# A change to a kernel

A Trainium2 kernel in Tile. Each change is traced through the code before it is run; then its result is given, and at the end why.

## The inputs

From the reference program:

~~~python
D_MODEL = 1024
BATCH = 1
SEQ = 1024
DEPTH = 1
MLA_HEADS = 8
QK_NOPE = 64
QK_ROPE = 32
V_HEAD = 64
Q_LORA = 256
KV_LORA = 128
ROPE_THETA = 10000.0
Q_BLOCK = 128
MLA_WIDTH = MLA_HEADS * V_HEAD
RWKV_HEADS = 8
RWKV_HEAD = 64
RWKV_WIDTH = RWKV_HEADS * RWKV_HEAD
DECAY_LORA = 64
A_LORA = 64
GATE_LORA = 128
GN_EPS = 64e-5
N_BRANCHES = 2
MIX_WIDTH = MLA_WIDTH + RWKV_WIDTH
FFN_HIDDEN = 2816
CONV_WIDTH = 3
NORM_EPS = 1e-6
MLA_COLS = Q_LORA + KV_LORA + QK_ROPE
RWKV_COLS = 3 * RWKV_WIDTH + A_LORA + 2 * DECAY_LORA + 2 * GATE_LORA
GATE_COLS = N_BRANCHES * D_MODEL
IN_COLS = MLA_COLS + RWKV_COLS + GATE_COLS
kernel_name = "hybrid_mla_rwkv7_gated_encoder"
~~~

The reference program's inputs, by name, type and shape:

~~~text
x: float32 [1, 1024, 1024]
positions: int32 [1, 1024]
norm_mix_g: float32 [1, 1024]
w_in: float32 [1, 1024, 4448]
b_gate: float32 [1, 2, 1024]
q_a_norm_g: float32 [1, 256]
kv_a_norm_g: float32 [1, 128]
w_uq: float32 [1, 256, 768]
w_ukv: float32 [1, 128, 1024]
qn_norm_g: float32 [1, 64]
qr_norm_g: float32 [1, 32]
kn_norm_g: float32 [1, 64]
kr_norm_g: float32 [1, 32]
shift_mu: float32 [1, 2, 1984]
w0: float32 [1, 2, 512]
w2: float32 [1, 2, 64, 512]
a0: float32 [1, 512]
a2: float32 [1, 64, 512]
g2: float32 [1, 2, 128, 512]
k_k: float32 [1, 512]
k_a: float32 [1, 512]
r_k: float32 [1, 8, 64]
ln_x_g: float32 [1, 512]
ln_x_b: float32 [1, 512]
w_o: float32 [1, 1024, 1024]
w_merge: float32 [1, 1024, 1024]
norm_ffn_g: float32 [1, 1024]
w_ffn_gate: float32 [1, 1024, 2816]
w_ffn_up: float32 [1, 1024, 2816]
ffn_conv_w: float32 [1, 3, 2816]
ffn_conv_b: float32 [1, 2816]
w_ffn_down: float32 [1, 2816, 1024]
~~~

## The kernel

This version passes the check below. Parts that the changes do not touch are left out, as marked.

~~~python
import math
from contextlib import ExitStack
import numpy as np
import concourse.bass as bass
import concourse.tile as tile
from concourse import mybir
from concourse._compat import with_exitstack
F32 = mybir.dt.float32
R = mybir.dt.float32r
I32 = mybir.dt.int32
AF = mybir.ActivationFunctionType
ALU = mybir.AluOpType
AX_X = mybir.AxisListType.X
PSUM = bass.MemoryType.PSUM
DRAM = bass.MemoryType.DRAM
D = 1024
T = 1024
FFN = 2816
NF = FFN // 128
NCH = 16
C = 64
NPAIR = 4
DECAY = math.exp(-0.5)
GN_EPS = 64e-5
EPS = 1e-6
GROUPS = ((0, 6), (6, 12), (12, 17), (17, 22))
C_ID, C_B64, C_ONE, C_CTR, C_B16, C_MF, C_TI = 0, 128, 256, 384, 512, 640, 768
C_FREQ = 1280
C_EPS = 1281
C_GNE = 1282
C_KKB = 1283
NCONST = 1284
KK_SHIFT = 22
SC_BUFS = 2
NG_A = 8
# ... lines 36 to 45 stand in the diff
    ("gmix", 8), ("bgate", 16), ("mp", 16), ("mn", 16), ("gqa", 2), ("gkva", 1), ("gqn", 1), ("gkn", 1),
    ("gq1", 1), ("gq2", 1), ("gkr", 1), ("w0f", 4), ("w0b", 4), ("a0", 4), ("kk", 4), ("ka", 4), ("rk", 4),
    ("lng", 4), ("lnb", 4), ("gffn", 8), ("cw0", NF), ("cw1", NF), ("cw2", NF), ("cb", NF),
)
VOFF = {}
_o = 0
for _n, _w in VSPEC:
    VOFF[_n] = _o
    _o += _w
NVEC = _o
T_CQ, T_CKV, T_L1, T_L2, T_GF, T_GB, T_RKV, T_GATE = 0, 2, 3, 4, 5, 6, 7, 19
NT_IN = 35
@with_exitstack
def block_kernel(ctx: ExitStack, tc: tile.TileContext, a):
    nc = tc.nc
    V, S, G = nc.vector, nc.scalar, nc.gpsimd
    mult, add, sub = ALU.mult, ALU.add, ALU.subtract
    H = (slice(0, 64), slice(64, 128))
    NOSYNC = mybir.DependencyInfo(mybir.DependencyClass.NoSync, mybir.DependencyReason.DATA)
    def pool(name, bufs=1, side="left", space=bass.MemoryType.SB):
        return tc.tile_pool(name=name, bufs=bufs, side=side, space=space, reuse_waits="tile")
    def psum(name, bufs=1, side="left"):
        return tc.tile_pool(name=name, bufs=bufs, side=side, space=PSUM, reuse_waits="tile")
    cp = ctx.enter_context(pool("cp"))
    dr = ctx.enter_context(tc.tile_pool(name="dr", bufs=1, space=DRAM))
    SETS = {AF.Exp: "natural_log_exp_and_others", AF.Ln: "natural_log_exp_and_others", AF.Sigmoid: "sigmoid_and_others",
            AF.Tanh: "sigmoid_and_others", AF.Sin: "trig_and_small", AF.Silu: "silu_and_others"}
    cur = {"set": None, "load": None, "group": []}
    def act(out, in_, func, **kw):
        name = SETS.get(func)
        if name is None:
            return S.activation(out, in_, func, **kw)
        if name != cur["set"]:
            ld = S.preload_act_table_set(name)
            for g in cur["group"]:
                tc.add_manual_dep(ld.ins, g.ins.name, NOSYNC, reason="table set order")
            if cur["load"] is not None and not cur["group"]:
                tc.add_manual_dep(ld.ins, cur["load"].ins.name, NOSYNC, reason="table set order")
            cur.update(set=name, load=ld, group=[])
        i = S.activation(out, in_, func, **kw)
        tc.add_manual_dep(i.ins, cur["load"].ins.name, NOSYNC, reason="table set order")
        cur["group"].append(i)
        return i
# ... lines 89 to 92 left out
    ident = cst[:, C_ID:C_ID + 128]
    b64 = cst[:, C_B64:C_B64 + 128]
    ones = cst[:, C_ONE:C_ONE + 128]
    ctr = cst[:, C_CTR:C_CTR + 128]
# ... lines 97 to 100 left out
    def vc(name, i=0, rows=slice(0, 128)):
        o = VOFF[name] + i
        return vec[rows, o:o + 1]
    def dt(name, shape):
        return dr.tile(shape, F32, name=name)
    d_gate = [dt(f"d_gate{j}", [128, T]) for j in range(16)]
    d_gl = [dt(f"d_gl{d}", [128, T]) for d in range(2)]
    d_rw = {q: [dt(f"d_{q}{p}", [128, T]) for p in range(NPAIR)]
            for q in ("r", "k", "v", "kk", "nb", "s0", "s1", "bo")}
    d_qh = [dt(f"d_qh{h}", [96, T]) for h in range(8)]
    d_ql = [dt(f"d_ql{h}", [96, T]) for h in range(8)]
# ... lines 112 to 119 left out
    def halves(n=T):
        return [slice(i, i + 512) for i in range(0, n, 512)]
    def split(x, hi, lo, eng=None):
        S.copy(hi, x)
        (eng or G).tensor_tensor(out=lo, in0=x, in1=hi.bitcast(F32), op=sub)
    wpool = {}
    def wload(src, n, tag="w"):
        wp = wpool[0]
        raw = wp.tile([128, n], F32, tag="wraw", name=f"{tag}raw")
        nc.sync.dma_start(raw, src)
        hi = wp.tile([128, n], R, tag="whi", name=f"{tag}hi")
        lo = wp.tile([128, n], R, tag="wlo", name=f"{tag}lo")
        split(raw, hi, lo)
        return hi, lo
    def mm3(ps, wh, wl, xs, first=True, last=True):
        n = len(xs)
        for k, (xh, xl) in enumerate(xs):
            ws = slice(k * 128, (k + 1) * 128)
            for hs in halves():
                nc.tensor.matmul(ps[:, hs], wh[:, ws], xh[:, hs], start=(first and k == 0), stop=False)
                nc.tensor.matmul(ps[:, hs], wh[:, ws], xl[:, hs], start=False, stop=False)
            for hs in halves():
                nc.tensor.matmul(ps[:, hs], wl[:, ws], xh[:, hs], start=False, stop=(last and k == n - 1))
    def mm32(ps, w, x, first=True, last=True):
        for hs in halves():
            nc.tensor.matmul(ps[:, hs], w, x[:, hs], start=first, stop=last)
    def rsqrt_(out, ss, scale, bias):
        act(out, ss, AF.Ln, scale=scale, bias=bias)
        act(out, out, AF.Exp, scale=-0.5)
    scb_ = ExitStack()
    cbp = scb_.enter_context(pool("cbp"))
    smask = cbp.tile([128, 512], F32, name="smask")
    G.memset(smask, 1.0)
    G.memset(smask.rearrange("p (c t) -> p c t", t=C)[:, :, 0:1], 0.0)
    TTt = [cbp.tile([128, NCH, C], F32, name=f"TT{d}") for d in range(2)]
    for d in range(2):
        G.memset(TTt[d], 0.0)
    saR = ExitStack()
    psA = saR.enter_context(psum("psA", 2, "right"))
    hp = saR.enter_context(pool("hp", side="right"))
    hh = hp.tile([128, 8, T], R, name="hh")
    hl = hp.tile([128, 8, T], R, name="hl")
    wpool[0] = saR.enter_context(pool("wpa", 2, side="right"))
# ... lines 163 to 165 left out
    psm = saL.enter_context(psum("psm", 2))
    def mid():
        return psm.tile([128, T], F32, tag="m2", name="m2")
    with pool("xp") as xp:
        xt = xp.tile([128, 8, T], F32, name="xt")
        ss = mid()
        for k in range(8):
            nc.sync.dma_start(xt[:, k, :], a["xT"][k * 128:(k + 1) * 128, :])
            sq = xp.tile([128, T], F32, tag="xsq", name="xsq", bufs=2)
            S.activation(sq, xt[:, k, :], AF.Square)
# ... lines 176 to 183 left out
    ap_ = saL.enter_context(pool("ap"))
    tp = saL.enter_context(pool("tp", 3))
    c0 = ap_.tile([128, 16], F32, name="c0")
    om, on = VOFF["mp"], VOFF["mn"]
    V.tensor_tensor(out=c0, in0=vec[:, om:om + 16], in1=vec[:, on:on + 16], op=add)
    V.tensor_scalar(c0, c0, -1.0, 1.0, op0=mult, op1=add)
    ka1 = ap_.tile([128, 4], F32, name="ka1")
    oka = VOFF["ka"]
    V.tensor_scalar(ka1, vec[:, oka:oka + 4], -1.0, 1.0, op0=mult, op1=add)
    gqs = ap_.tile([128, 3], F32, name="gqs")
    for i, n in enumerate(("gqn", "gq1", "gq2")):
        V.tensor_scalar(gqs[:, i:i + 1], vc(n), 1.0 / math.sqrt(96.0), None, op0=mult)
    def tt(n, bufs=None, tag="tp"):
# ... lines 197 to 199 left out
        ps = big()
        mm3(ps, wh, wl, hx)
        return ps
    def shift(ps, i, out):
        S.activation(out, ps, AF.Identity, scale=c0[:, i:i + 1])
        V.scalar_tensor_tensor(out=out[:, 1:], in0=ps[:, :-1], scalar=vc("mp", i), in1=out[:, 1:], op0=mult, op1=add)
        V.scalar_tensor_tensor(out=out[:, :-1], in0=ps[:, 1:], scalar=vc("mn", i), in1=out[:, :-1], op0=mult, op1=add)
    def normed(tiles, wts, gains, n, outs):
        ssq = mid()
        for i, t in enumerate(tiles):
            sq = tt("sq")
            S.activation(sq, t, AF.Square)
# ... lines 212 to 218 left out
    def rotary_tables():
        posi = tp.tile([128, T], I32, tag="tp", name="posi")
        nc.sync.dma_start(posi, a["pos"].to_broadcast([128, T]))
# ... lines 222 to 225 left out
        for dst, off, fin in ((sinT, 0.0, 0.0), (cosT, 0.25, 0.5 * math.pi)):
            kq = tt("kq")
            V.tensor_scalar(kq, ang, 1.0 / (2 * math.pi), off, op0=mult, op1=add)
            V.tensor_scalar(kq, kq, magic, -magic, op0=add, op1=add)
            src = ang
            rest = 2 * math.pi
            for bits in (8, 8, 8, 24):
                if bits == 24:
                    cc = float(np.float32(rest))
                else:
                    m, e = math.frexp(rest)
                    cc = math.ldexp(math.floor(m * 2 ** bits), e - bits)
                rest -= cc
                V.scalar_tensor_tensor(out=dst, in0=kq, scalar=-cc, in1=src, op0=mult, op1=add)
                src = dst
            pi_ = 3.1415925
            if fin:
                V.tensor_scalar(dst, dst, fin, pi_, op0=add, op1=ALU.min)
                V.tensor_scalar(dst, dst, -pi_, None, op0=ALU.max)
            else:
                V.tensor_scalar(dst, dst, pi_, -pi_, op0=ALU.min, op1=ALU.max)
# ... lines 247 to 250 left out
        ps = inproj(T_CQ + i)
# ... lines 252 to 254 left out
    ps = inproj(T_CKV)
    ckv = tt("ckv", bufs=3, tag="cq")
    S.copy(ckv, ps)
# ... lines 258 to 264 left out
    cqh = ap_.tile([128, 2, T], R, name="cqh")
    cql = ap_.tile([128, 2, T], R, name="cql")
# ... lines 267 to 269 left out
    ckh = ap_.tile([128, T], R, name="ckh")
    ckl = ap_.tile([128, T], R, name="ckl")
    split(ckv, ckh, ckl, V)
    def key_rope():
        kro = slice(64, 128)
        sq = tt("sqk")
        S.activation(sq[kro, :], l2[kro, :], AF.Square)
        ssq = mid()
        for hs in halves():
# ... lines 279 to 282 left out
        V.scalar_tensor_tensor(out=kr[kro, :], in0=l2[kro, :], scalar=vc("gkr", 0, kro), in1=rs[kro, :], op0=mult, op1=mult)
        A_, B_ = slice(64, 96), slice(96, 128)
        ka, kb = tt("ka", 2, "hi"), tt("kb", 2, "lo")
        V.tensor_tensor(out=ka[A_, :], in0=kr[A_, :], in1=cosT[A_, :], op=mult)
        V.tensor_tensor(out=kb[A_, :], in0=kr[B_, :], in1=sinT[B_, :], op=mult)
        V.tensor_tensor(out=ka[A_, :], in0=ka[A_, :], in1=kb[A_, :], op=sub)
        V.tensor_tensor(out=ka[B_, :], in0=kr[B_, :], in1=cosT[B_, :], op=mult)
        V.tensor_tensor(out=kb[B_, :], in0=kr[A_, :], in1=sinT[A_, :], op=mult)
        V.tensor_tensor(out=ka[B_, :], in0=ka[B_, :], in1=kb[B_, :], op=add)
        krh = tp.tile([128, T], R, tag="tp", name="krh")
        krl = tp.tile([128, T], R, tag="tp", name="krl")
        split(ka[kro, :], krh[kro, :], krl[kro, :], V)
        for dst, src in ((d_krh, krh), (d_krl, krl)):
            nc.sync.dma_start(dst[0:16, :], src[64:80, :].bitcast(F32))
            nc.sync.dma_start(dst[16:32, :], src[96:112, :].bitcast(F32))
# ... lines 298 to 302 left out
    def hilo(x):
        hi = tp.tile([128, T], R, tag="hi", name="hi", bufs=2)
        lo = tp.tile([128, T], R, tag="lo", name="lo", bufs=2)
# ... lines 306 to 310 left out
        ps = mid()
# ... lines 312 to 315 left out
        ps = mid()
        mm3(ps, wh, wl, [(ckh, ckl)])
        return ps
    def mla_nope(j):
        for up, g, dh, dl in ((up_q, gqs[:, 0:1], d_qh, d_ql), (up_k, vc("gkn"), d_kh, d_kl)):
# ... lines 321 to 324 left out
            for dst, src in ((dh, hi), (dl, lo)):
                for i in range(2):
                    nc.sync.dma_start(dst[2 * j + i][0:64, :], src[64 * i:64 * i + 64, :].bitcast(F32))
    def mla_rope():
        qs = []
        for i in range(2):
            ps = up_q(4 + i)
            q = tt("q1", 3, "cq")
            S.copy(q, ps)
            qs.append(q)
        normed(qs, b16, [gqs[:, 1:2], gqs[:, 2:3]], 32.0, qs)
        q1, q2 = qs
        for half, (x, y, op) in enumerate(((q1, q2, sub), (q2, q1, add))):
            o, t = tt("o"), tt("t")
            V.tensor_tensor(out=o, in0=x, in1=cosT, op=mult)
            G.tensor_tensor(out=t, in0=y, in1=sinT, op=mult)
            V.tensor_tensor(out=o, in0=o, in1=t, op=op)
            hi, lo = hilo(o)
            for dst, src in ((d_qh, hi), (d_ql, lo)):
                for h in range(8):
                    nc.sync.dma_start(dst[h][64 + 16 * half:80 + 16 * half, :], src[16 * h:16 * h + 16, :].bitcast(F32))
    def mla_v():
        wh, wl = wload(a["w_uv"], 512)
        for kt in range(0, 8, 2):
            ps = mid()
            for j in range(2):
                ks = slice((kt + j) * 128, (kt + j + 1) * 128)
                o = ps[:, j * 512:(j + 1) * 512]
                nc.tensor.matmul(o, ckh[:, ks], wh, start=True, stop=False)
                nc.tensor.matmul(o, ckl[:, ks], wh, start=False, stop=False)
                nc.tensor.matmul(o, ckh[:, ks], wl, start=False, stop=True)
            hi = tp.tile([128, T], R, tag="hi", name="vhi", bufs=2)
            lo = tp.tile([128, T], R, tag="lo", name="vlo", bufs=2)
            S.copy(hi, ps)
            V.tensor_tensor(out=lo, in0=ps, in1=hi.bitcast(F32), op=sub)
            for dst, src in ((d_vh, hi), (d_vl, lo)):
                for j in range(2):
                    nc.sync.dma_start(dst[:, :, kt + j, :].rearrange("a p c -> p a c"),
                                      src[:, j * 512:(j + 1) * 512].bitcast(F32).rearrange("p (a c) -> p a c", a=4))
    def rw_in(p):
        rt, kt, vt = tt("rt", 1, "rt"), tt("kt", 1, "kt"), tt("vt", 1, "vt")
        shift(inproj(T_RKV + 3 * p), 4 + p, rt)
        nc.sync.dma_start(d_rw["r"][p], rt)
        shift(inproj(T_RKV + 3 * p + 1), 8 + p, kt)
        shift(inproj(T_RKV + 3 * p + 2), 12 + p, vt)
        nc.sync.dma_start(d_rw["v"][p], vt)
        return rt, kt, vt
    def rw_prep(p, rt, kt, vt):
        cs = slice(p * 128, (p + 1) * 128)
        at = tt("at", 1, "at")
        for dst, wt, src, bias, key in (
            (at, a2w[0:64, cs], l1[0:64, :], vc("a0", p), None),
            (None, a2w[64:128, cs], l1[64:128, :], vc("w0f", p), "s0"),
            (None, w2b[:, cs], l2[0:64, :], vc("w0b", p), "s1"),
        ):
            ps = mid()
            mm32(ps, wt, src)
            if dst is None:
                dst = tt("sg")
            act(dst, ps, AF.Sigmoid, bias=bias)
            if key:
                nc.sync.dma_start(d_rw[key][p], dst)
        sq = tt("sq")
        S.activation(sq, kt, AF.Square, scale=vc("kk", p))
# ... lines 389 to 392 left out
        act(nr, nr, AF.Ln, scale=float(2.0 ** KK_SHIFT))
        act(nr, nr, AF.Exp, scale=-0.5, bias=kkb)
        kk = tt("kk")
        V.scalar_tensor_tensor(out=kk, in0=kt, scalar=vc("kk", p), in1=nr, op0=mult, op1=mult)
        nc.sync.dma_start(d_rw["kk"][p], kk)
        nb = tt("nb")
        V.scalar_tensor_tensor(out=nb, in0=at, scalar=-1.0, in1=kk, op0=mult, op1=mult)
        nc.sync.dma_start(d_rw["nb"][p], nb)
        kf = tt("kf")
        S.activation(kf, at, AF.Identity, scale=vc("ka", p), bias=ka1[:, p:p + 1])
        G.tensor_tensor(out=kf, in0=kf, in1=kt, op=mult)
        nc.sync.dma_start(d_rw["k"][p], kf)
        rk = tt("rk")
        V.scalar_tensor_tensor(out=rk, in0=rt, scalar=vc("rk", p), in1=kf, op0=mult, op1=mult)
# ... lines 407 to 409 left out
        V.tensor_tensor(out=bo, in0=bs, in1=vt, op=mult)
        nc.sync.dma_start(d_rw["bo"][p], bo)
    def gates_gen(j, gp):
        wh, wl = wload(a["w_in"][T_GATE + j], 1024)
        ps = big()
        for k in range(8):
            mm3(ps, wh[:, k * 128:(k + 1) * 128], wl[:, k * 128:(k + 1) * 128], hx[k:k + 1], k == 0, k == 7)
            if k < 7:
                yield 1280
        for hs in halves():
            gt = gp.tile([128, 512], F32, tag="gt", name="gt", bufs=1)
            S.activation(gt, ps[:, hs], AF.Identity, bias=vc("bgate", j))
            nc.sync.dma_start(d_gate[j][:, hs], gt)
        yield 1280
    def gates(j0, j1, gp):
        for j in range(j0, j1):
            for _ in gates_gen(j, gp):
                pass
    for p in range(NPAIR):
# ... lines 429 to 435 left out
        gates(p * NG_A // 4, (p + 1) * NG_A // 4, tp)
    for d in range(2):
        gl = tt("gl")
        shift(inproj(T_GF + d), 2 + d, gl)
        act(gl, gl, AF.Sigmoid)
        nc.sync.dma_start(d_gl[d], gl)
    saL.close()
    sb = ExitStack()
    pw = sb.enter_context(psum("pw"))
    wk = sb.enter_context(pool("wk"))
    def v3(t):
        return t.rearrange("p (c t) -> p c t", t=C)
    def scb():
        return pw.tile([128, 512], F32, tag="sc", name="sc", bufs=SC_BUFS)
    def ctb():
        return pw.tile([128, 2, C], F32, tag="ct", name="ct", bufs=CT_BUFS)
    HT = (slice(0, 512), slice(512, 1024))
    DS = (slice(0, 8), slice(8, 16))
# ... lines 454 to 538 stand in the diff
            nt, nj = 31 - s, s // 2 + 1
            tm = wk.tile([128, 32, 16], F32, tag="tm", name="tm")
            V.tensor_tensor(out=tm[:, 0:nt, 0:nj], in0=IN[:, s, s + 1:32][:, :, None].to_broadcast([128, nt, nj]),
                            in1=Ti[:, s, 0:nj][:, None, :].to_broadcast([128, nt, nj]), op=mult)
            V.tensor_tensor(out=Ti[:, s + 1:32, 0:nj], in0=Ti[:, s + 1:32, 0:nj], in1=tm[:, 0:nt, 0:nj], op=add)
        Tq = wk.tile([128, 16, 32], F32, tag="tm", name="Tq")
        S.copy(Tq, Ti.rearrange("p t j -> p j t"))
        dT = dr.tile([2, 2, 16, 2 * NCH, 32], F32, tag="dT", name="dT", bufs=2)
        dU = dr.tile([2, 32, 2 * NCH, 16], F32, tag="dU", name="dU", bufs=2)
        for h in range(2):
            for b in range(2):
                i0 = (h * 2 + b) * 32
# ... lines 551 to 569 stand in the diff
            for b in range(2):
                r0 = h * 64 + b * 32
# ... lines 572 to 578 stand in the diff
        for c in range(NCH):
            for h in range(2):
                ia, ib = slice(h * 64, h * 64 + 32), slice(h * 64 + 32, h * 64 + 64)
                nc.tensor.matmul(p3[ib, c], NM[ia, c, 32:64], U[ia, :, c, :], start=True, stop=True)
        for h in range(2):
            ib = slice(h * 64 + 32, h * 64 + 64)
            for i in range(2):
                (S.copy if i else V.tensor_copy)(Y[ib].rearrange("p c (j q) -> p c j q", q=2)[:, :, :, i], p3[ib, :, i, :])
        yield "y", 1300
        ps = scb()
        p3 = ps.rearrange("p (c t) -> p c t", t=32)
        for c in range(NCH):
            for h in range(2):
                ia, ib = slice(h * 64, h * 64 + 32), slice(h * 64 + 32, h * 64 + 64)
                nc.tensor.matmul(p3[ia, c], Y[ib, c, :], TT[ib, c, 32:64], start=True, stop=True)
# ... lines 594 to 605 stand in the diff
        def chunk_out(i, Sp, sa):
            ct = ctb()
            for d, hs in each():
# ... lines 609 to 615 stand in the diff
        for i in range(8):
            fin = w == 1 and i == 7
            first = Sc is None
            ct = ctb()
            for d, hs in each():
                nc.tensor.matmul(ct[hs, d, :], AK[hs, 8 * d + i, 0:64], V2[hs, 8 * d + i, :], start=(d == 0),
# ... lines 622 to 628 stand in the diff
                chunk_out(*o_late)
            if not first and not fin:
                sm = wk.tile([128, 2, C], F32, tag="sm", name="sm", bufs=2)
                V.tensor_tensor(out=sm, in0=Sc, in1=pcv[:, :, i:i + 1].to_broadcast([128, 2, C]), op=mult)
            yield 0
            ct = ctb()
            for d, hs in each():
                nc.tensor.matmul(ct[hs, d, :], TT[hs, 8 * d + i, :], rh[hs, d, :], start=(d == 0), stop=(d == 1))
            sa = wk.tile([128, 2, C], F32, tag="sa", name="sa", bufs=3)
            V.tensor_copy(sa, ct)
            yield 0
            Sp = Sc
            if not fin:
                ct = ctb()
                for d, hs in each():
                    nc.tensor.matmul(ct[hs, d, :], BT[hs, 8 * d + i, 64:128], V2[hs, 8 * d + i, :], start=(d == 0), stop=False)
                for d, hs in each():
                    nc.tensor.matmul(ct[hs, d, :], BT[hs, 8 * d + i, 0:64], sa[hs, d, :], start=False, stop=(d == 1))
                Sc = wk.tile([128, 2, C], F32, tag="Sc", name="Sc", bufs=3)
                if first:
                    V.tensor_copy(Sc, ct)
                else:
                    V.tensor_tensor(out=Sc, in0=ct, in1=sm, op=add)
            o_late = (i, Sp, sa)
            yield 0
        state["S"] = Sc
        chunk_out(*o_late)
    def gnorm(p, w, osb):
        if w == 0:
            state["ob"] = wk.tile([128, T], F32, tag="ob", name="ob")
        ob = state["ob"]
        for d in range(2):
            hs = HT[w ^ d]
            g2 = wk.tile([128, 128], F32, tag="g2", name="g2")
            nc.sync.dma_start(g2, a["g2"][:, d, p * 128:(p + 1) * 128])
            bo = wk.tile([128, 512], F32, tag="gbo", name="gbo")
            nc.sync.dma_start(bo, d_rw["bo"][p][:, hs])
            gl = wk.tile([128, 512], F32, tag="ggl", name="ggl")
            nc.sync.dma_start(gl, d_gl[d][:, hs])
            sq = wk.tile([128, 512], F32, tag="gy", name="gsq", bufs=2)
            S.activation(sq, osb[:, d, :], AF.Square)
            yield 0
            ps = scb()
            nc.tensor.matmul(ps, b64, sq, start=True, stop=True)
            rs = wk.tile([128, 512], F32, tag="grs", name="grs")
            rsqrt_(rs, ps, 1.0 / 64, gneps)
            V.scalar_tensor_tensor(out=rs, in0=osb[:, d, :], scalar=vc("lng", p), in1=rs, op0=mult, op1=mult)
            y = wk.tile([128, 512], F32, tag="gy", name="gy", bufs=2)
            V.scalar_tensor_tensor(out=y, in0=rs if d == 0 else rs[:, ::-1], scalar=vc("lnb", p), in1=bo, op0=add, op1=add)
            yield 853
            ps = scb()
            nc.tensor.matmul(ps, g2, gl, start=True, stop=True)
            if w == 0:
                V.tensor_tensor(out=ob[:, hs], in0=ps, in1=y, op=mult)
            else:
                V.tensor_tensor(out=y, in0=ps, in1=y, op=mult)
                G.tensor_tensor(out=ob[:, hs], in0=ob[:, hs], in1=y, op=add)
            yield 853
        if w == 1:
            nc.sync.dma_start(d_ob[p], ob)
    wk0 = sb.enter_context(pool("wk0"))
# ... lines 690 to 736 stand in the diff
        V.tensor_scalar(vh[:, 4 * i:4 * i + 4, 64:128], z, 0.0, 1.0, op0=mult, op1=add)
        V.tensor_scalar(vl[:, 4 * i:4 * i + 4, 64:128], z, 0.0, None, op0=mult)
    def maxima(h):
        qh, kh = qk[h % 2]
        mx2 = at.tile([128, 8, 2], F32, tag="mx2", name="mx2", bufs=2)
        for qt in range(8):
            for i2, hs in enumerate(halves()):
                ps = pv.tile([128, 512], F32, tag="st", name="mxp", bufs=3)
                nc.tensor.matmul(ps, qh[0:96, qt * 128:(qt + 1) * 128], kh[0:96, hs], start=True, stop=True)
                V.tensor_reduce(out=mx2[:, qt, i2:i2 + 1], in_=ps, axis=AX_X, op=ALU.max)
                yield 213
        mx = at.tile([128, 8], F32, tag="mx", name="mx", bufs=2)
        V.tensor_tensor(out=mx, in0=mx2[:, :, 0], in1=mx2[:, :, 1], op=ALU.max)
        yield 0
        pm = pv.tile([128, 512], F32, tag="st", name="pm", bufs=3)
        nc.tensor.transpose(pm[0:8, 0:128], mx, ident)
        mr = at.tile([8, 128], R, tag="mr", name="mr", bufs=2)
        S.activation(mr, pm[0:8, 0:128], AF.Copy, scale=-1.0)
        dm = dr.tile([8, 128], F32, tag="dm", name="dm", bufs=2)
        nc.sync.dma_start(dm, mr.bitcast(F32))
        nc.sync.dma_start(qh[96:97, :].bitcast(F32), dm.rearrange("a b -> (a b)")[None, :])
        yield 213
    def load_h(h):
        qh, kh = qk[h % 2]
        nc.sync.dma_start(qh[0:96, :].bitcast(F32), d_qh[h])
# ... lines 762 to 768 stand in the diff
        for dst, src in ((vh, d_vh), (vl, d_vl)):
            for i in range(2):
                nc.sync.dma_start(dst[:, ks, 128 * i:128 * i + 64].bitcast(F32), src[p, :, ks, 64 * i:64 * i + 64])
    def attention():
        load_h(0)
        yield 0
        yield from maxima(0)
        for part in range(2):
            load_l(0, part)
            load_v(0, part)
        late = []
        po = {}
        oa = {}
        def values(h, q2, kt, ph, pl):
            p, i = h // 2, h % 2
            own, oth = H[i], H[1 - i]
            vs = slice(64 * i, 64 * i + 128)
            qs = HT[q2]
            if kt == 0:
                po[0] = pv.tile([128, 512], F32, tag="pv", name="po")
                if i == 0 and q2 == 0:
                    oa[0] = at.tile([128, T], F32, tag="oa", name="oa")
            nc.tensor.matmul(po[0], vh[:, kt, vs], ph, start=(kt == 0), stop=False)
            nc.tensor.matmul(po[0], vh[:, kt, vs], pl, start=False, stop=False)
            nc.tensor.matmul(po[0], vl[:, kt, vs], ph, start=False, stop=(kt == 7))
            if kt == 7:
                rc = at.tile([128, 512], F32, tag="rc", name="rc")
                act(rc[own, :], po[0][oth, :], AF.Ln)
                act(rc[own, :], rc[own, :], AF.Exp, scale=-1.0)
                V.tensor_tensor(out=oa[0][own, qs], in0=po[0][own, :], in1=rc[own, :], op=mult)
                if i == 1 and q2 == 1:
                    nc.sync.dma_start(d_oa[p], oa[0])
            if i == 1 and q2 == 1 and kt % 4 == 3 and p < NPAIR - 1:
                load_v(p + 1, kt // 4)
        for h in range(8):
            qh, kh = qk[h % 2]
            nxt = maxima(h + 1) if h < 7 else iter(())
            done = 0
            for q2 in range(2):
                qs = HT[q2]
# ... lines 809 to 817 stand in the diff
                    pl = at.tile([128, 512], R, tag="pl", name="pl", bufs=PH_BUFS)
                    split(pe, ph, pl)
                    if q2 == 1 and kt % 4 == 3 and h < 7:
                        load_l(h + 1, kt // 4)
                    cost = 640
                    late.append((h, q2, kt, ph, pl))
                    step = q2 * 8 + kt
                    if step == 0 and h < 7:
                        load_h(h + 1)
                    while done < min(18, 18 * (step - 3) // 9):
                        cost += next(nxt, 0)
                        done += 1
                    yield cost
                    if len(late) > LAG:
                        values(*late.pop(0))
                        yield 640
        while late:
            values(*late.pop(0))
# ... lines 836 to 875 stand in the diff
        gn = gnorm(p, w, osb)
        next(gn)
    for _ in att:
        next(gn, None)
    for _ in gn:
        pass
    sb.close()
    scb_.close()
    psc = ctx.enter_context(psum("psc", 4))
    wpool[0] = ctx.enter_context(pool("wpc", 2))
    def big4():
        return psc.tile([128, T], F32, tag="b4", name="b4")
    xp2 = ctx.enter_context(pool("xp2"))
    x2 = xp2.tile([128, 8, T], F32, name="x2")
    for j in range(8):
        nc.sync.dma_start(x2[:, j, :], a["xT"][j * 128:(j + 1) * 128, :])
    with ExitStack() as sc2:
        op = sc2.enter_context(pool("op", side="right"))
        oh = op.tile([128, 8, T], R, name="oh")
        ol = op.tile([128, 8, T], R, name="ol")
        yp = sc2.enter_context(pool("yp", side="right"))
        yh = yp.tile([128, 8, T], R, name="yh")
        yl = yp.tile([128, 8, T], R, name="yl")
        for i in range(8):
            t = yp.tile([128, T], F32, tag="gt0", name="ld")
            nc.sync.dma_start(t, (d_oa + d_ob)[i])
            split(t, oh[:, i, :], ol[:, i, :], V)
        for j in range(8):
# ... lines 904 to 913 left out
            V.tensor_tensor(out=acc[0], in0=acc[0], in1=acc[1], op=add)
            split(acc[0], yh[:, j, :], yl[:, j, :], V)
        for j in range(8):
# ... lines 917 to 919 left out
            V.tensor_tensor(out=x2[:, j, :], in0=ps, in1=x2[:, j, :], op=add)
    h2p = ctx.enter_context(pool("h2p", side="right"))
    h2h = h2p.tile([128, 8, T], R, name="h2h")
    h2l = h2p.tile([128, 8, T], R, name="h2l")
    fp = ctx.enter_context(pool("fp", side="right"))
    ss = big4()
    for k in range(8):
        sq = fp.tile([128, T], F32, tag="f0", name="sq2", bufs=2)
        S.activation(sq, x2[:, k, :], AF.Square)
# ... lines 929 to 933 left out
        V.scalar_tensor_tensor(out=xn, in0=x2[:, k, :], scalar=vc("gffn", k), in1=rs, op0=mult, op1=mult)
        split(xn, h2h[:, k, :], h2l[:, k, :], V)
    h2x = [(h2h[:, k, :], h2l[:, k, :]) for k in range(8)]
    sh = fp.tile([128, 6, T], R, name="sh")
    sl = fp.tile([128, 6, T], R, name="sl")
    for gi, (f0, f1) in enumerate(GROUPS):
        for f in range(f0, f1):
# ... lines 941 to 947 left out
            S.activation(cv, pg, AF.Identity, scale=vc("cw1", f), bias=vc("cb", f))
            V.scalar_tensor_tensor(out=cv[:, 1:], in0=pg[:, :-1], scalar=vc("cw0", f), in1=cv[:, 1:], op0=mult, op1=add)
            V.scalar_tensor_tensor(out=cv[:, :-1], in0=pg[:, 1:], scalar=vc("cw2", f), in1=cv[:, :-1], op0=mult, op1=add)
            sg = fp.tile([128, T], F32, tag="f1", name="sg2", bufs=2)
            act(sg, cv, AF.Silu)
            V.tensor_tensor(out=sg, in0=pu, in1=sg, op=mult)
            split(sg, sh[:, f - f0, :], sl[:, f - f0, :], V)
        n = f1 - f0
        for j in range(8):
# ... lines 957 to 959 left out
            V.tensor_tensor(out=x2[:, j, :], in0=ps, in1=x2[:, j, :], op=add)
            if gi == len(GROUPS) - 1:
                nc.sync.dma_start(a["outT"][j * 128:(j + 1) * 128, :], x2[:, j, :])
def _consts():
# ... lines 964 to 978 left out
    inv = np.float32(10000.0) ** (-np.arange(0, 32, 2, dtype=np.float32) / np.float32(32))
    c[:, C_FREQ] = inv.astype(np.float32)[p % 16]
# ... lines 981 to 989 left out
def _layout(x):
# ... lines 991 to 1013 left out
    vals = {
# ... lines 1015 to 1019 left out
        "w0f": _cols(g["w0"][0, 0]), "w0b": _cols(g["w0"][0, 1]), "a0": _cols(g["a0"][0]), "kk": _cols(g["k_k"][0]),
# ... lines 1021 to 1024 left out
    vecs = np.concatenate([vals[n] for n, _ in VSPEC], 1)
    return {
        "xT": g["x"][0].T, "pos": g["positions"].astype(np.int32), "consts": _consts(), "vecs": vecs,
# ... lines 1028 to 1045 left out
~~~

## The check

Each version is built for the chip and then run in the instruction-level simulator with its race detector on. The run must end, and the outputs must be finite and agree with the reference within bounds. A version can fail by a data race, a semaphore race, a deadlock, NaN or inf, wrong values, a read of memory that it has not written, or a refusal by the build. The simulator fills memory that was never written with NaN and refuses most reads of bytes that still belong to an earlier tile. Tile gives a tile its slot at its first write; tiles of one tag take their slots in the order in which the code first writes them, while other ready work may be reordered; a deadlock over slots is found when the kernel is built.

## Change 1, to the kernel above

~~~diff
--- before.py
+++ after.py
@@ -36,10 +36,17 @@
 PE_BUFS = 2
 PH_BUFS = 4
 LAG = 3
-PREP_END = 16
-P0_AT = 19
-Y_AT = (20, 22)
-PREP0 = {**{k: 2 for k in range(8, 22)}, 50: 1, 54: 1}
+PROLOGUE = {
+    0: ((0, 0, "a0", 9), (0, 0, "a1", 9)), 6: ((0, 0, None, 2),), 7: ((0, 0, None, 2),), 8: ((0, 0, "inv", 9), (0, 1, "b0", 9)),
+    10: ((0, 1, "b1", 9),), **{k: ((0, 1, None, 1),) for k in range(14, 38)}, 26: ((0, 1, None, 1), (0, 0, "u", 9)),
+    38: ((0, 0, "y", 9), (1, 0, "a0", 9)), 41: ((0, 0, "t", 9), (1, 0, "a1", 9),),
+    **{k: ((1, 0, None, 1),) for k in range(48, 52)}, 52: ((1, 0, "inv", 9),), 60: ((1, 1, "b0", 9),),
+}
+SLOT = {
+    0: ((1, 1, "b1", 9),), **{k: ((1, 1, None, 2),) for k in range(2, 14)}, 13: ((1, 1, None, 2), (2, 0, "a0", 9), (1, 0, "u", 9)),
+    14: ((2, 0, "a1", 9),), 15: ((1, 0, "y", 9),), 17: ((1, 0, "t", 9),),
+    18: ((2, 0, None, 2),), 19: ((2, 0, None, 2),), 20: ((2, 0, "inv", 9),), 22: ((2, 1, "b0", 9),),
+}
 QUOTA = (0.09, 0.205, 0.32, 0.435, 0.55, 0.665, 0.78, 1.0)
 CT_BUFS = 2
 VSPEC = (
@@ -454,85 +461,56 @@
     mk = cst[:, C_MF:C_MF + 128]
     mo = mk[:, None, :].to_broadcast([128, 4, 128])
     state = {}
-    def prep(p, w, n, q):
-        def ld(src):
-            t = wk.tile([128, T], F32, tag="ld", name="ld", bufs=3)
-            nc.sync.dma_start(t, src)
-            return t
-        def dirs(t):
-            return v3(t[:, HT[w]]), v3(t[:, HT[1 - w]][:, ::-1])
-        sg = wk.tile([128, T], F32, tag="ld", name="sg", bufs=3)
-        for d in range(2):
-            hs = HT[w ^ d]
-            nc.sync.dma_start(sg[:, hs], d_rw[f"s{d}"][p][:, hs])
-        for d in range(2):
-            t = sg[:, HT[w]] if d == 0 else sg[:, HT[1 - w]][:, ::-1]
-            V.tensor_tensor_scan(t, smask, t, 0.0, mult, add)
+    def half(src):
+        t = wk.tile([128, 512], F32, tag="ld", name="ld", bufs=4)
+        nc.sync.dma_start(t, src)
+        return t
+    def dirs(d, t):
+        return v3(t if d == 0 else t[:, ::-1])
+    def prep_a(p, w, n, q):
+        hts = (HT[w], HT[1 - w])
         Pp = wk.tile([128, NCH, C + 1], F32, tag="Pp", name="Pp")
         iP = wk.tile([128, NCH, C], F32, tag="iP", name="iP")
         pin, pex, last = Pp[:, :, 1:65], Pp[:, :, 0:64], Pp[:, :, 64:65]
         G.memset(Pp[:, :, 0:1], 1.0)
-        for d, t in enumerate(dirs(sg)):
-            act(pin[:, DS[d]], t, AF.Exp, scale=-DECAY)
-            act(iP[:, DS[d]], t, AF.Exp, scale=DECAY)
-        pcs = wk.tile([128, NCH], F32, tag="pcs", name="pcs", bufs=2)
+        for d in range(2):
+            sg = half(d_rw[f"s{d}"][p][:, hts[d]])
+            t = sg if d == 0 else sg[:, ::-1]
+            V.tensor_tensor_scan(t, smask, t, 0.0, mult, add)
+            act(pin[:, DS[d]], dirs(d, sg), AF.Exp, scale=-DECAY)
+            act(iP[:, DS[d]], dirs(d, sg), AF.Exp, scale=DECAY)
+        pcs = wk.tile([128, NCH], F32, tag="pcs", name="pcs", bufs=3)
         V.tensor_copy(pcs[:, :, None], last)
-        pre = {"kk": ld(d_rw["kk"][p]), "nb": ld(d_rw["nb"][p])}
-        yield "p0", 0
-        own = wk1_[0] if n % 2 else wk0
-        AX = own.tile([128, NCH, 128], F32, tag="AX", name="AX")
+        q.update(pin=pin, pcs=pcs)
+        yield "a0", 0
         BK = wk.tile([128, NCH, 128], F32, tag="BK", name="BK")
-        for key, eng, dst, f in (("kk", V, AX[:, :, 0:64], pex), ("nb", G, BK[:, :, 0:64], iP),
-                                 ("r", V, AX[:, :, 64:128], pin), ("k", G, BK[:, :, 64:128], iP)):
-            src = pre[key] if key in pre else ld(d_rw[key][p])
-            for d, t in enumerate(dirs(src)):
-                eng.tensor_tensor(out=dst[:, DS[d]], in0=t, in1=f[:, DS[d]], op=mult)
-        vt = ld(d_rw["v"][p])
-        vr = wk.tile([128, 512], F32, tag="tm", name="vr")
-        S.copy(vr, vt[:, HT[1 - w]][:, ::-1])
-        yield "p1", 0
-        V2 = own.tile([128, NCH, C], F32, tag="V2", name="V2")
-        for d, src in enumerate((vt[:, HT[w]], vr)):
+        AXk = wk.tile([128, NCH, C], F32, tag="AXk", name="AXk", bufs=3)
+        for key, eng, dst, f in (("nb", G, BK[:, :, 0:64], iP), ("kk", V, AXk, pex), ("k", G, BK[:, :, 64:128], iP)):
+            for d in range(2):
+                eng.tensor_tensor(out=dst[:, DS[d]], in0=dirs(d, half(d_rw[key][p][:, hts[d]])), in1=f[:, DS[d]], op=mult)
+        q.update(BK=BK, AXk=AXk)
+        yield "a1", 0
+        NM = wk.tile([128, NCH, C], F32, tag="NM", name="NM")
+        for c0_ in (0, 8):
             ps = scb()
             p3 = ps.rearrange("p (c t) -> p c t", t=C)
             for c in range(8):
                 for hs in H:
-                    nc.tensor.matmul(p3[hs, c, :], src[:, c * 64:(c + 1) * 64], ctr[:, hs], start=True, stop=True)
+                    nc.tensor.matmul(p3[hs, c, :], BK[hs, c0_ + c, 0:64], AXk[hs, c0_ + c, :], start=True, stop=True)
                 if c == 3:
-                    yield "v2", 650
-            S.copy(V2[:, DS[d], :], p3)
-            yield "v2", 650
-        NM = wk.tile([128, NCH, C], F32, tag="NM", name="NM")
-        QB = own.tile([128, NCH, C], F32, tag="QB", name="QB")
-        AK = own.tile([128, NCH, 128], F32, tag="AK", name="AK")
-        for j in range(2):
-            for c0_ in range(0, NCH, 4):
-                ps = scb()
-                p3 = ps.rearrange("p (c t) -> p c t", t=128)
-                for c in range(4):
-                    for hs in H:
-                        nc.tensor.matmul(p3[hs, c, :], BK[hs, c0_ + c, 64 * j:64 * j + 64], AX[hs, c0_ + c, :],
-                                         start=True, stop=True)
-                    if c == 1:
-                        yield "sc", 650
-                cc = slice(c0_, c0_ + 4)
-                if j == 0:
-                    V.tensor_tensor(out=NM[:, cc, :], in0=p3[:, :, 0:64], in1=mo[:, :, 0:64], op=mult)
-                    V.tensor_tensor(out=QB[:, cc, :], in0=p3[:, :, 64:128], in1=mo[:, :, 64:128], op=mult)
-                else:
-                    V.tensor_tensor(out=AK[:, cc, :], in0=p3, in1=mo, op=mult)
-                if j == 0 and c0_ == 12:
-                    dn = dr.tile([2, 2, NCH, 32, 32], F32, tag="dn", name="dn", bufs=2)
-                    for h in range(2):
-                        for b in range(2):
-                            r0 = h * 64 + b * 32
-                            nc.sync.dma_start(dn[h, b].rearrange("c s t -> s c t"), NM[r0:r0 + 32, :, b * 32:b * 32 + 32])
-                    IN = wk.tile([128, 32, 32], F32, tag="iP", name="IN")
-                    for i in range(4):
-                        nc.sync.dma_start(IN[32 * i:32 * i + 32], dn[i // 2, i % 2][None].to_broadcast([2, NCH, 32, 32]))
-                yield "sc", 650
-            bk = BK[:, :, 64 * j:64 * j + 64]
-            G.tensor_tensor(out=bk, in0=bk, in1=pcs[:, :, None].to_broadcast([128, NCH, C]), op=mult)
+                    yield "nm", 650
+            V.tensor_tensor(out=NM[:, c0_:c0_ + 8, :], in0=p3, in1=mk[:, None, 0:64].to_broadcast([128, 8, C]), op=mult)
+            if c0_ == 0:
+                yield "nm", 650
+        dn = dr.tile([2, 2, NCH, 32, 32], F32, tag="dn", name="dn", bufs=2)
+        for h in range(2):
+            for b in range(2):
+                r0 = h * 64 + b * 32
+                nc.sync.dma_start(dn[h, b].rearrange("c s t -> s c t"), NM[r0:r0 + 32, :, b * 32:b * 32 + 32])
+        IN = wk.tile([128, 32, 32], F32, tag="iP", name="IN")
+        for i in range(4):
+            nc.sync.dma_start(IN[32 * i:32 * i + 32], dn[i // 2, i % 2][None].to_broadcast([2, NCH, 32, 32]))
+        yield "nm", 650
         Ti = wk.tile([128, 32, 16], F32, tag="Ti", name="Ti")
         S.copy(Ti, cst[:, C_TI:C_TI + 512].rearrange("p (t j) -> p t j", j=16))
         for s in range(31):
@@ -551,19 +529,7 @@
                 nc.sync.dma_start(dT[h, b].rearrange("j q t -> q j t"), Tq[i0:i0 + 32])
                 if b == 0:
                     nc.sync.dma_start(dU[h].rearrange("t q j -> q t j"), Ti[i0:i0 + 32])
-        BT = own.tile([128, NCH, 128], F32, tag="BT", name="BT")
-        for j in range(2):
-            for c0_ in range(0, NCH, 8):
-                ps = scb()
-                p3 = ps.rearrange("p (c t) -> p c t", t=C)
-                for c in range(8):
-                    for hs in H:
-                        nc.tensor.matmul(p3[hs, c, :], BK[hs, c0_ + c, 64 * j:64 * j + 64], ident[hs, hs],
-                                         start=True, stop=True)
-                    if c == 3:
-                        yield "bt", 650
-                S.copy(BT[:, c0_:c0_ + 8, 64 * j:64 * j + 64], p3)
-                yield "bt", 650
+        yield "inv", 0
         TT = TTt[n % 2]
         U = wk.tile([128, 2, NCH, 16], F32, tag="Ti", name="U")
         for h in range(2):
@@ -572,7 +538,7 @@
                 nc.sync.dma_start(TT[r0:r0 + 32, :, b * 32:b * 32 + 32],
                                   dT[h, b].rearrange("j (q c) t -> (j q) c t", q=2))
             nc.sync.dma_start(U[h * 64:h * 64 + 32].rearrange("p q c j -> p (q c) j"), dU[h])
-        yield "inv", 0
+        yield "u", 0
         Y = wk.tile([128, NCH, 32], F32, tag="tm", name="Y")
         ps = scb()
         p3 = ps.rearrange("p (c q j) -> p c q j", q=2, j=16)
@@ -594,12 +560,80 @@
         for h in range(2):
             ia = slice(h * 64, h * 64 + 32)
             (S.copy if h else V.tensor_copy)(TT[ia, :, 32:64], p3[ia])
-        q.update(AX=AX, QB=QB, AK=AK, BT=BT, V2=V2, TT=TT, pcs=pcs)
+        q.update(TT=TT)
         yield "t", 1300
+    def prep_b(p, w, n, q):
+        hts = (HT[w], HT[1 - w])
+        rr = [half(d_rw["r"][p][:, hts[d]]) for d in range(2)]
+        yield "b0", 0
+        own = wk1_[0] if n % 2 else wk0
+        AXk, BK = q["AXk"], q["BK"]
+        AXr = own.tile([128, NCH, C], F32, tag="AXr", name="AXr")
+        for d in range(2):
+            V.tensor_tensor(out=AXr[:, DS[d]], in0=dirs(d, rr[d]), in1=q["pin"][:, DS[d]], op=mult)
+        vs = [half(d_rw["v"][p][:, hts[d]]) for d in range(2)]
+        vr = wk.tile([128, 512], F32, tag="ld", name="vr", bufs=4)
+        S.copy(vr, vs[1][:, ::-1])
+        yield "b1", 0
+        V2 = own.tile([128, NCH, C], F32, tag="V2", name="V2")
+        for d, src in enumerate((vs[0], vr)):
+            ps = scb()
+            p3 = ps.rearrange("p (c t) -> p c t", t=C)
+            for c in range(8):
+                for hs in H:
+                    nc.tensor.matmul(p3[hs, c, :], src[:, c * 64:(c + 1) * 64], ctr[:, hs], start=True, stop=True)
+                if c == 3:
+                    yield "v2", 650
+            S.copy(V2[:, DS[d], :], p3)
+            yield "v2", 650
+        QB = own.tile([128, NCH, C], F32, tag="QB", name="QB")
+        for c0_ in (0, 8):
+            ps = scb()
+            p3 = ps.rearrange("p (c t) -> p c t", t=C)
+            for c in range(8):
+                for hs in H:
+                    nc.tensor.matmul(p3[hs, c, :], BK[hs, c0_ + c, 0:64], AXr[hs, c0_ + c, :], start=True, stop=True)
+                if c == 3:
+                    yield "qb", 650
+            V.tensor_tensor(out=QB[:, c0_:c0_ + 8, :], in0=p3, in1=mk[:, None, 64:128].to_broadcast([128, 8, C]), op=mult)
+            yield "qb", 650
+        AK = own.tile([128, NCH, 128], F32, tag="AK", name="AK")
+        for j in range(2):
+            if j == 0:
+                bk = BK[:, :, 0:64]
+                G.tensor_tensor(out=bk, in0=bk, in1=q["pcs"][:, :, None].to_broadcast([128, NCH, C]), op=mult)
+            for c0_ in (0, 8):
+                ps = scb()
+                p3 = ps.rearrange("p (c t) -> p c t", t=C)
+                for c in range(8):
+                    for hs in H:
+                        nc.tensor.matmul(p3[hs, c, :], BK[hs, c0_ + c, 64:128], (AXk, AXr)[j][hs, c0_ + c, :],
+                                         start=True, stop=True)
+                    if c == 3:
+                        yield "ak", 650
+                V.tensor_tensor(out=AK[:, c0_:c0_ + 8, 64 * j:64 * j + 64], in0=p3,
+                                in1=mk[:, None, 64 * j:64 * j + 64].to_broadcast([128, 8, C]), op=mult)
+                yield "ak", 650
+        bk = BK[:, :, 64:128]
+        G.tensor_tensor(out=bk, in0=bk, in1=q["pcs"][:, :, None].to_broadcast([128, NCH, C]), op=mult)
+        BT = own.tile([128, NCH, 128], F32, tag="BT", name="BT")
+        q.update(AXr=AXr, QB=QB, AK=AK, BT=BT, V2=V2)
+        for j in range(2):
+            for c0_ in (0, 8):
+                ps = scb()
+                p3 = ps.rearrange("p (c t) -> p c t", t=C)
+                for c in range(8):
+                    for hs in H:
+                        nc.tensor.matmul(p3[hs, c, :], BK[hs, c0_ + c, 64 * j:64 * j + 64], ident[hs, hs],
+                                         start=True, stop=True)
+                    if c == 3:
+                        yield "bt", 650
+                S.copy(BT[:, c0_:c0_ + 8, 64 * j:64 * j + 64], p3)
+                yield "bt", 650
     def each():
         return [(d, hs) for d in range(2) for hs in H]
     def chain(w, q, osb):
-        AX, QB, AK, BT, V2, TT, pcs = (q[n] for n in ("AX", "QB", "AK", "BT", "V2", "TT", "pcs"))
+        AXk, AXr, QB, AK, BT, V2, TT, pcs = (q[n] for n in ("AXk", "AXr", "QB", "AK", "BT", "V2", "TT", "pcs"))
         pcv = pcs.rearrange("p (d c) -> p d c", d=2)
         Sc = state["S"] if w else None
         o_late = None
@@ -609,7 +643,7 @@
                 nc.tensor.matmul(ct[hs, d, :], V2[hs, 8 * d + i, :], AK[hs, 8 * d + i, 64:128], start=(d == 0), stop=False)
             if Sp is not None:
                 for d, hs in each():
-                    nc.tensor.matmul(ct[hs, d, :], Sp[hs, d, :], AX[hs, 8 * d + i, 64:128], start=False, stop=False)
+                    nc.tensor.matmul(ct[hs, d, :], Sp[hs, d, :], AXr[hs, 8 * d + i, :], start=False, stop=False)
             for d, hs in each():
                 nc.tensor.matmul(ct[hs, d, :], sa[hs, d, :], QB[hs, 8 * d + i, :], start=False, stop=(d == 1))
             S.copy(osb[:, :, i * 64:(i + 1) * 64], ct)
@@ -622,7 +656,7 @@
                                  stop=(first and d == 1))
             if not first:
                 for d, hs in each():
-                    nc.tensor.matmul(ct[hs, d, :], AX[hs, 8 * d + i, 0:64], Sc[hs, d, :], start=False, stop=(d == 1))
+                    nc.tensor.matmul(ct[hs, d, :], AXk[hs, 8 * d + i, :], Sc[hs, d, :], start=False, stop=(d == 1))
             rh = wk.tile([128, 2, C], F32, tag="rh", name="rh", bufs=2)
             S.copy(rh, ct)
             if o_late is not None:
@@ -690,47 +724,43 @@
     wk1_ = []
     units = [(p, w) for p in range(NPAIR) for w in range(2)]
     qs_ = [{} for _ in units]
-    preps = [prep(p, w, n, qs_[n]) for n, (p, w) in enumerate(units)]
-    def advance(g, until=None, count=1):
+    preps = [(prep_a(p, w, n, qs_[n]), prep_b(p, w, n, qs_[n])) for n, (p, w) in enumerate(units)]
+    def advance(n, part, until=None, count=1):
         cost = 0
-        while count > 0:
-            x = next(g, None)
+        while n < 8 and count > 0:
+            x = next(preps[n][part], None)
             if x is None:
-                return None
+                break
             if x[1]:
                 count -= 1
             cost += x[1]
             if x[0] == until:
                 break
         return cost
-    man = sb.enter_context(tc.manual_schedule(engines={mybir.EngineType.PE}))
+    tc_man = sb.enter_context(tc.manual_schedule(engines={mybir.EngineType.PE}))
     with pool("gp", 1, side="right") as gp:
         def rest_of_gates():
             for j in range(NG_A, 16):
                 yield from gates_gen(j, gp)
-        g = rest_of_gates()
-        n = (16 - NG_A) * 8
-        pos = PREP0
-        for k in range(n):
-            next(g)
-            if k in pos:
-                for _ in range(pos[k]):
-                    advance(preps[0])
-        next(g, None)
-        while advance(preps[0]) is not None:
-            pass
-        advance(preps[1], "p0")
+        for k, _ in enumerate(rest_of_gates()):
+            for n, part, until, count in PROLOGUE.get(k, ()):
+                advance(n, part, until, count)
     saR.close()
     pv = sb.enter_context(psum("pv", 1, "right"))
     wk1_.append(sb.enter_context(pool("wk1", side="right")))
     at = sb.enter_context(pool("at", side="right"))
     vh, vl = (at.tile([128, 8, 192], R, name=f"v{x}") for x in "hl")
     qk = [(at.tile([128, T], R, name=f"qh{i}"), at.tile([128, T], R, name=f"kh{i}")) for i in range(2)]
-    ql, kl = at.tile([96, T], R, name="ql"), at.tile([96, T], R, name="kl")
+    ql, kl = at.tile([128, T], R, name="ql"), at.tile([128, T], R, name="kl")
     for qh, kh in qk:
         nc.sync.dma_start(kh[64:96, :].bitcast(F32), d_krh)
         for hs in halves():
-            V.tensor_scalar(kh[96:97, hs], smask[0:1, :], 0.0, 1.0, op0=mult, op1=add)
+            for t in (qh, kh):
+                V.tensor_scalar(t[96:128, hs], smask[96:128, :], 0.0, None, op0=mult)
+            V.tensor_scalar(kh[96:97, hs], smask[96:97, :], 0.0, 1.0, op0=mult, op1=add)
+    for hs in halves():
+        for t in (ql, kl):
+            V.tensor_scalar(t[96:128, hs], smask[96:128, :], 0.0, None, op0=mult)
     nc.sync.dma_start(kl[64:96, :].bitcast(F32), d_krl)
     for i in range(2):
         z = smask[:, 0:256].rearrange("p (c t) -> p c t", t=64)
@@ -762,7 +792,7 @@
         nc.sync.dma_start(kh[0:64, :].bitcast(F32), d_kh[h])
     def load_l(h, part):
         hs = HT[part]
-        nc.sync.dma_start(ql[:, hs].bitcast(F32), d_ql[h][:, hs])
+        nc.sync.dma_start(ql[0:96, hs].bitcast(F32), d_ql[h][:, hs])
         nc.sync.dma_start(kl[0:64, hs].bitcast(F32), d_kl[h][:, hs])
     def load_v(p, part):
         ks = slice(4 * part, 4 * part + 4)
@@ -809,9 +839,9 @@
                 for kt in range(8):
                     ks = slice(kt * 128, (kt + 1) * 128)
                     ps = pv.tile([128, 512], F32, tag="st", name="st", bufs=3)
-                    nc.tensor.matmul(ps, kh[0:97, ks], qh[0:97, qs], start=True, stop=False)
-                    nc.tensor.matmul(ps, kh[0:96, ks], ql[:, qs], start=False, stop=False)
-                    nc.tensor.matmul(ps, kl[:, ks], qh[0:96, qs], start=False, stop=True)
+                    nc.tensor.matmul(ps, kh[:, ks], qh[:, qs], start=True, stop=False)
+                    nc.tensor.matmul(ps, kh[:, ks], ql[:, qs], start=False, stop=False)
+                    nc.tensor.matmul(ps, kl[:, ks], qh[:, qs], start=False, stop=True)
                     pe = at.tile([128, 512], F32, tag="pe", name="pe", bufs=PE_BUFS)
                     act(pe, ps, AF.Exp)
                     ph = at.tile([128, 512], R, tag="ph", name="ph", bufs=PH_BUFS)
@@ -836,40 +866,24 @@
             yield 640
     att = attention()
     ATT = 16 * 213 + 213 + 8 * 16 * 1280 + 7 * 17 * 213
-    PREP = 28 * 650 + 2600
     gn = None
     sent = 0.0
     for u, (p, w) in enumerate(units):
         osb = wk.tile([128, 2, 512], F32, tag="osb", name="osb", bufs=2)
-        pq = preps[u + 1] if u < 7 else iter(())
         quota = ATT * QUOTA[u]
-        base, spent, mine = sent, 0.0, 0.0
-        extra = (4 * 853 if gn else 0) + (PREP if u < 7 else 0)
-        total = quota - base + extra
+        spent = 0.0
+        total = quota - sent + (4 * 853 if gn else 0) + (24 * 650 + 2600 if u < 7 else 0) + (4 * 650 if u < 6 else 0)
         for k, _ in enumerate(chain(w, qs_[u], osb)):
-            if k == 0:
-                advance(pq, "p1")
-            elif k <= 2:
-                spent += advance(pq) or 0
-            elif k < PREP_END:
-                for _ in range(2):
-                    spent += advance(pq, "inv") or 0
-            elif k in Y_AT:
-                spent += advance(pq) or 0
-            if k == P0_AT and u < 6:
-                advance(preps[u + 2], "p0")
+            for dn_, part, until, count in SLOT.get(k, ()):
+                spent += advance(u + dn_, part, until, count)
             if gn and k >= 1:
-                x = next(gn, None)
-                spent += x or 0
+                spent += next(gn, None) or 0
             while spent < total * (k + 1) / 24 and sent < quota:
                 x = next(att, None)
                 if x is None:
                     break
                 sent += x
                 spent += x
-        if u < 7:
-            while advance(pq) is not None:
-                pass
         if gn:
             for _ in gn:
                 pass
~~~

### Trace

**Step 1, the hunks.**
- Constants: `PREP_END`, `P0_AT`, `Y_AT`, `PREP0` become the tables `PROLOGUE` and `SLOT`.
- `prep` splits into `prep_a` and `prep_b`. `ld` goes from 3 x 4096 B to 4 x 2048 B. `AX` becomes `AXk` (wk, 3 bufs) and `AXr` (own). `pcs` goes from 2 to 3 bufs. `vr` moves from tag `tm` to `ld`. QB, AK and NM are computed in separate groups of 8 chunks.
- A new yield `"inv"` stands before the TT/U loads, and `"u"` after them.
- `chain` reads `AXk` and `AXr`.
- `advance` takes a unit and a part; the prologue and slot loops are rewritten.
- `ql`, `kl` have 128 rows; rows 96..127 of qh, kh, ql, kl are zeroed; score matmuls contract over 128 rows.

**Step 2, do the generators run to their ends?** One `gates_gen` yields 7 + 1 = 8 times; eight gates give k = 0..63, covering key 60. `prep_a` yields a0, a1, four nm, inv, u, y, t. In `PROLOGUE`, k=0 reaches a1, k=6 and 7 take two nm each, and k=8 reaches inv; u is at 26, y at 38, t at 41. The literal 26 overrides the range entry but repeats its `(0, 1, None, 1)`. `prep_b` has v2 4, qb 4, ak 8, bt 8 = 24 costed yields, and k=14..37 is 24 trips. Unit 1 reaches a0 at 38, a1 at 41, nm at 48..51, inv at 52, b0 at 60.

`chain` yields 3 x 8 = 24 times, k = 0..23. `SLOT` 2..13 gives 12 x 2 = 24 for unit u+1, and the override at 13 keeps the count of 2. Its u, y, t come at 13, 15, 17. Unit u+2 gets a0, a1, 2+2 nm, inv, b0 at 13, 14, 18, 19, 20, 22. For u=6 and 7, `while n < 8` skips missing units. Unit 7 finishes during u=6. No work is lost.

**Step 3, names before use.** `own = wk1_[0] if n % 2 else wk0` stands after yield b0. Unit 1 stops at b0 at k=60 and resumes in slot 0, after `wk1_.append`. `q["AXk"]`, `q["BK"]` and `q["pin"]` are set before a0 and a1. `chain` needs TT: `q.update(TT=TT)` precedes yield t, reached at 41 for unit 0 and at slot 17 for the others. `half` inside `mla_rope` is a local name and does not replace the function.

**Step 4, can a one-buffer tag cross?** Each is safe where all readers of the old tile are issued before the next first write.
- `Pp`: unit 1 written at 38, `pin` read at slot 0 of u=0; unit 2's Pp at slot 13. Unit 0's last read is at 10.
- `BK`: unit 0's reads end at 37, unit 1 writes at 41. Unit 1's bt ends at slot 13, and within that tuple `(1, 1, None, 2)` comes first; unit 2 writes at 14.
- `NM`: unit 0 read by y at 38, unit 1 written at 49. Unit 1 read at slot 15, unit 2 written at 18.
- `Ti`/`U`: Ti0 8, U0 26, read at 38; Ti1 52, U1 slot 13, read 15; Ti2 slot 20.
- `tm`: Y lives from 15 to 17, with Tq and tm at 20; in the prologue it lives 38 to 41, with tm at 52.
- `iP`/`IN`: iP's last reader is in a1, and IN is read before inv; the next iP comes later.

No reader is placed after the tile that would evict it, so no slot cycle arises here.

**Step 5, the multi-buffer tags.** `ld` with four slots: at b1 the tiles rr0, rr1, v0, v1 fill them, then `vr` needs rr0. Its reader, the AXr multiply, is already issued. v0 and vr are read by v2 at slots 2 and 3; the next ld is sg at 13. rr of unit u+2 waits from slot 22 to slot 0 with no ld between. `AXk`, 3 slots: during chain u the live units are u, u+1, u+2; unit u+3 writes in chain u+1 at slot 14, after chain u has ended, its last `chunk_out` included. The same count holds for `pcs`. `AXr` in wk0: unit 2 writes in chain 1, after chain 0.

**Step 6, PSUM tag `sc`, two slots.** A group spans the c==3 yield. In slots each visit takes two yields, so groups close before y, t or gnorm open theirs. In the prologue only u intrudes at 26, and it uses no PSUM. psA 4 banks + sc 2 + ct 2 = 8; later st 3 + pv 1 replace psA. Every prep matmul has start and stop true, so clearing a bank's bits harms no sum. The PSUM consumers take one PSUM input and one SBUF mask.

**Step 7, is the arithmetic kept?** `sg` d=1 is HT[1-w], scanned and read reversed, as before. NM and QB use unscaled `BK[:, :, 0:64]`; the first `pcs` scaling of that half follows QB. AK uses unscaled `BK[:, :, 64:128]` for both j, and that half is scaled afterwards. BT then reads both halves scaled. The old order gave the same values. AK columns 0:64 come from AXk with mask 0:64, columns 64:128 from AXr with mask 64:128. `chain` uses AXk for rh and AXr for output, matching the old halves.

**Step 8, TT and DRAM scratch.** Unit u+1 loads `TTt[(u+1)%2]` at slot 13 of u; chain u-1, its last reader, has ended. dT and dU of unit u+2 are written at slot 20, after unit u+1's were read at 13.

**Step 9, the 128-row scores.** Who writes rows 96..127? `V.tensor_scalar(t[96:128, hs], smask[96:128, :], 0.0, None, op0=mult)` covers both halves of all six tiles. kh[96] is then set to 1 and qh[96] gets the negated maximum by DMA. Product 2 adds kh[96]·ql[96] = 1·0; product 3 adds kl[96]·qh[96] = 0 times a finite number. Rows 97..127 are zero on both sides. ql rows 0:96 and kl rows 0:64 come from `load_l`, kl 64:96 from `d_krl`. Later loads leave the zero rows alone. Start partition 96 with 32 rows stays in one quadrant.

**Step 10, space.** Attention phase:
- wk: ld 8192, Pp 4160, iP 4096, pcs 192, BK 8192, NM 4096, Ti 2048, tm 2048, AXk 12288, osb 8192, ob 4096, gnorm's others 10752, chain's smalls 5120 = 73472.
- wk0 + wk1 = 57344; at = 64704; cbp 10240; cst and vec about 5920.

Total 211680 against about 208 KiB; the change adds 64 B to the old version. Prologue: 5920 + 10240 + 73472 + 28672 + 65536 + 24576 + 2048 = 210464, 4160 more than before and about 2400 below the limit. Lines 89 to 92, 97 to 100 and 163 to 165 are left out, so small extra tiles there are not counted.

**Step 11, weighing.** No fault was found. The riskiest new access is the full-height read `kh[:, ks]`, `ql[:, qs]`, closed by the zeroing of `t[96:128, hs]`. Next come BK's handover, closed by tuple order at slot 13, and the prologue's space. The forecast is a pass, with remaining doubt on space and unseen lines.

Verdict before the run: it passes the check (chance of passing: 87 in 100).

### Result

The version passed the check.

## Why change 1 passed

A near version read memory that it had not written, or went out of bounds:

~~~text
RuntimeError: Attempt to read data for sbuf tensor BT_3223 (id: 384) accessed memory that's potentially conflicting with
  - kt_2080 (line 204, id: 253)
  - vt_2081 (line 204, id: 254)
~~~

From that version to this one:

~~~diff
--- before.py
+++ after.py
@@ -39,11 +39,11 @@
 PROLOGUE = {
     0: ((0, 0, "a0", 9), (0, 0, "a1", 9)), 6: ((0, 0, None, 2),), 7: ((0, 0, None, 2),), 8: ((0, 0, "inv", 9), (0, 1, "b0", 9)),
-    10: ((0, 1, "b1", 9),), **{k: ((0, 1, None, 1),) for k in range(14, 34)}, 26: ((0, 1, None, 1), (0, 0, "u", 9)),
-    35: ((0, 0, "y", 9),), 38: ((0, 0, "t", 9),), 36: ((1, 0, "a0", 9),), 39: ((1, 0, "a1", 9),),
-    **{k: ((1, 0, None, 1),) for k in range(46, 50)}, 50: ((1, 0, "inv", 9),), 60: ((1, 1, "b0", 9),),
+    10: ((0, 1, "b1", 9),), **{k: ((0, 1, None, 1),) for k in range(14, 38)}, 26: ((0, 1, None, 1), (0, 0, "u", 9)),
+    38: ((0, 0, "y", 9), (1, 0, "a0", 9)), 41: ((0, 0, "t", 9), (1, 0, "a1", 9),),
+    **{k: ((1, 0, None, 1),) for k in range(48, 52)}, 52: ((1, 0, "inv", 9),), 60: ((1, 1, "b0", 9),),
 }
 SLOT = {
-    0: ((1, 1, "b1", 9),), **{k: ((1, 1, None, 2),) for k in range(2, 12)}, 12: ((2, 0, "a0", 9), (1, 0, "u", 9)),
-    13: ((2, 0, "a1", 9),), 15: ((1, 0, "y", 9),), 17: ((1, 0, "t", 9),),
+    0: ((1, 1, "b1", 9),), **{k: ((1, 1, None, 2),) for k in range(2, 14)}, 13: ((1, 1, None, 2), (2, 0, "a0", 9), (1, 0, "u", 9)),
+    14: ((2, 0, "a1", 9),), 15: ((1, 0, "y", 9),), 17: ((1, 0, "t", 9),),
     18: ((2, 0, None, 2),), 19: ((2, 0, None, 2),), 20: ((2, 0, "inv", 9),), 22: ((2, 1, "b0", 9),),
 }
@@ -873,5 +873,5 @@
         quota = ATT * QUOTA[u]
         spent = 0.0
-        total = quota - sent + (4 * 853 if gn else 0) + (20 * 650 + 2600 if u < 7 else 0) + (4 * 650 if u < 6 else 0)
+        total = quota - sent + (4 * 853 if gn else 0) + (24 * 650 + 2600 if u < 7 else 0) + (4 * 650 if u < 6 else 0)
         for k, _ in enumerate(chain(w, qs_[u], osb)):
             for dn_, part, until, count in SLOT.get(k, ()):
~~~

The place most easily broken is the count of `prep_b` steps. It has 24 costed yields: v2 4, qb 4, ak 8, bt 8. Nothing drains the generators any more: the old `while advance(...) is not None` loops are gone, so the tables alone decide whether the last copies are issued. Here `range(14, 38)` gives 24 single steps, and key 26 keeps its own. `range(2, 14)` gives 12 visits of two, and key 13 keeps its `(1, 1, None, 2)`.

The near version had `range(14, 34)` and `range(2, 12)`, 20 steps each. The 20th falls after bt's j=0 pair, so `S.copy(BT[:, c0_:c0_ + 8, 64 * j:64 * j + 64], p3)` was never issued for j=1. `q.update(...)` had already published BT, and `chain` reads `BT[hs, 8 * d + i, 64:128]`. Those bytes still belonged to `kt_2080` and `vt_2081`, which the message names. The unit is likely unit 0, whose BT lies in `wk0`; the message does not say.

The deciding rule is a code count: every costed yield must be consumed before the chain reads. The message shows the checker refusing bytes of earlier tiles. A chip run of the near version is not run; by the code it would multiply by stale data.

The trace in hindsight. Step 2 decided it: 24 costed yields against 24 trips in `PROLOGUE` and 12 x 2 in `SLOT`, both recounted and right. Step 6 is false in "The PSUM consumers take one PSUM input and one SBUF mask": the V2 and BT copies, `S.copy(V2[:, DS[d], :], p3)` and `S.copy(BT[...], p3)`, take no mask, which does no harm. Step 10's sums recompute to 211680 and 210464 bytes, but rested on left-out lines; the pass settles the space doubt for the build. Step 11 is false in saying that BK's handover is "closed by tuple order at slot 13": unit u+2 first writes BK in the a1 part at slot 14, a later slot than the last bt step at 13, so the order inside the tuple does not matter for BK. The pass settles that handover for the simulator.

To carry over. When a change replaces drain loops by a hand-written step table, count each generator's yields against the table's trips, overridden keys included, and check that the last write is issued before the first reader of a tile already handed over.
